# A change to a kernel

A Trainium2 kernel in raw Bass. Each change is traced through the code before it is run; then its result is given, and at the end why.

## The inputs

From the reference program:

~~~python
D_MODEL = 1024
BATCH = 1
SEQ = 256
DEPTH = 2
N_EVEN = (DEPTH + 1) // 2
N_ODD = DEPTH // 2
DN_ALPHA = (2.0 * DEPTH) ** 0.25
DN_BETA = (8.0 * DEPTH) ** -0.25
LN_EPS = 1e-5
NEG = -1e30
Q_BLOCK = 128
GM_WIDTH = D_MODEL // 2
GM_GROUPS = 4
GM_GROUP_DIM = GM_WIDTH // GM_GROUPS
GM_CHUNK = 128
MLA_HEADS = 8
MLA_NOPE = 64
MLA_ROPE = 32
MLA_V = 64
MLA_Q_RANK = D_MODEL // 4
MLA_KV_RANK = D_MODEL // 8
ROPE_BASE = 10000.0
AB_IN = 2 * GM_WIDTH + MLA_Q_RANK + MLA_KV_RANK + MLA_ROPE
AB_MIX = GM_WIDTH + MLA_HEADS * MLA_V
AB_SPLITS = (GM_WIDTH, 2 * GM_WIDTH, 2 * GM_WIDTH + MLA_Q_RANK,
             2 * GM_WIDTH + MLA_Q_RANK + MLA_KV_RANK)
NSA_HEADS = 16
NSA_GROUPS = 2
NSA_HPG = NSA_HEADS // NSA_GROUPS
NSA_DH = 64
NSA_CMP_LEN = 32
NSA_CMP_STRIDE = 16
NSA_CMP_HIDDEN = 256
NSA_SEL_LEN = 64
NSA_TOPK = 8
NSA_SEL_QBLOCK = 64
NSA_WINDOW = 512
NSA_BRANCHES = 3
NSA_KV = NSA_GROUPS * NSA_DH
C_MIX = NSA_HEADS * NSA_DH
NSA_FORCE = 1e4
MOE_GROUPS = 4
TOP_K = 2
def setup_inputs(seed=0):
    out = dict(first_inputs(seed))
    for name, value in second_inputs(seed + 1).items():
        if name != "x":
            out[name + "_2"] = value
    return out
def setup_inputs(seed=0):
    import zlib
    import numpy as np
    out = dict(_drawn_inputs(seed))
    spreads = {}
    factors = {'ab_gm_ln_b': 3.218,
     'ab_mla_q_norm': 4.335,
     'c_gate_b': 2.726,
     'mlstm_b_i_2': 45.608,
     'mlstm_norm_w_2': 3.019,
     'norm_xattn_w_2': 8.0,
     'norm_mem_w_2': 3.113,
     'norm_final_w_2': 8.411}
    for name, (base, spread) in spreads.items():
        noise = np.random.default_rng([zlib.crc32(name.encode()), seed]).standard_normal(out[name].shape)
        drawn = base * np.exp(spread * noise) if base else spread * noise
        out[name] = __import__('jax').numpy.asarray(drawn.astype(out[name].dtype))
    for name, factor in factors.items():
        out[name] = (out[name] * factor).astype(out[name].dtype)
    return out
~~~

## The kernel

This version passes the check below. Parts that the changes do not touch are left out, as marked.

~~~python
import math
from contextlib import ExitStack
import numpy as np
import concourse.bass as bass
from concourse import mybir
F32 = mybir.dt.float32
F32R = mybir.dt.float32r
I32 = mybir.dt.int32
U32 = mybir.dt.uint32
ALU = mybir.AluOpType
ACT = mybir.ActivationFunctionType
AX_X = mybir.AxisListType.X
P = 128
TOK = 256
TT = TOK // P
D = 1024
KD = D // P
# ... lines 18 to 23 left out
LN_EPS = 1e-5
RMS_EPS = 1e-6
class Signal:
    def __init__(self, sem):
        self.sem, self.count, self.base = sem, 0, 0
    def up(self, n=1):
        self.count += n
        return self.sem, n
    def at(self, n):
        assert n > 0
        return self.sem, self.base + n
# ... lines 35 to 37 left out
    def __init__(self, core):
        self.nc = core.nc
        self.buf, self.lows = core.sb_twice("weight_ring", [P, RING, SLOT])
        self.spare, self.highs = core.sb_twice("weights_high", [P, HIGHS, SLOT])
        self.full = [core.new_sem(f"weights_full_{i}") for i in range(RING)]
        self.used = core.new_sem("weights_used")
        self.high_ready, self.split_ready = core.new_sem("high_parts_ready"), core.new_sem("weights_split")
        self.loaded = [0] * RING
        self.tiles = 0
        self.split_tiles = []
        self.plan = []
    def view(self, n, kt, cols):
        return self.buf[:, n % RING, 0:kt * cols].rearrange("p (k n) -> p k n", k=kt)
    def low(self, n, kt, cols):
        return self.lows[:, n % RING, 0:kt * cols].rearrange("p (k n) -> p k n", k=kt)
    def high(self, s, kt, cols):
        return self.highs[:, s % HIGHS, 0:kt * cols].rearrange("p (k n) -> p k n", k=kt)
# ... lines 55 to 68 left out
    def __init__(self, ring, n, kt, cols, landed, s):
        self.ring, self.n, self.landed, self.s = ring, n, landed, s
        self.split_by = set()
        self.whole = ring.view(n, kt, cols)
        if s is not None:
            self.high, self.low = ring.high(s, kt, cols), ring.low(n, kt, cols)
# ... lines 75 to 97 left out
class Core:
    def __init__(self, nc, ctx):
        self.nc, self.ctx = nc, ctx
        self.signals = {}
        self.order = []
        self.ended = {True: 0, False: 0}
        self.own_products = 0
        self.names = {}
    def sb(self, name, shape, dt=F32, ctx=None):
        times = self.names[name] = self.names.get(name, 0) + 1
        return (ctx or self.ctx).enter_context(
            self.nc.sbuf_tensor(name if times == 1 else f"{name}_{times}", shape, dt))
# ... lines 110 to 115 left out
    def new_sem(self, name):
        return self.ctx.enter_context(self.nc.semaphore(name))
    def sig(self, name):
        if name not in self.signals:
            self.signals[name] = Signal(self.new_sem(name))
        return self.signals[name]
# ... lines 122 to 160 left out
    c.ident = c.sb("ident", [P, P])
    c.tri01 = c.sb("tri01", [P, P])
    c.ones = c.sb("ones", [P, P])
    c.S, c.S_rounded = c.sb_twice("scores", [P, 2, 8, TOK])
# ... lines 165 to 169 left out
    c.stats, c.rstd = c.sb("norm_stats", [P, 4, 8, 2]), c.sb("norm_rstd", [P, 4, 8, 1])
# ... lines 171 to 180 left out
    c.psum = c.ctx.enter_context(nc.psum_tensor("psum", [P, 8, 512], F32))
# ... lines 182 to 207 left out
    landed = c.sig(name)
# ... lines 209 to 213 left out
    landed = c.sig("params_landed")
# ... lines 215 to 223 left out
    turned, copied = c.sig(f"{name}_turned"), {"act": c.sig(f"{name}_copied_act"), "dve": c.sig(f"{name}_copied_dve"),
                                              "both": c.sig("turned_split")}
    high = c.sig("turned_high")
# ... lines 227 to 281 left out
    stats = c.stats
# ... lines 283 to 341 left out
    summed, rooted, ready = c.sig(f"squares_summed_{j}"), c.sig(f"rms_root_{j}"), c.sig(f"rms_diagonal_{j}")
# ... lines 343 to 370 left out
def rms_columns(c, parts, join=True):
    nc = c.nc
    turned, high, done = c.sig("rms_turned"), c.sig("rms_high"), c.sig("rms_split")
# ... lines 374 to 400 left out
def rms_steps(c, src, gain, y, landed, ready, junk):
    nc = c.nc
    summed, rooted, done = c.sig("squares_summed_0"), c.sig("rms_root_0"), c.sig("rms_diagonal_0")
# ... lines 404 to 426 left out
def half_norm_steps(c, h, gain, landed, ready):
    nc = c.nc
    summed, rooted, done = c.sig("squares_summed_0"), c.sig("rms_root_0"), c.sig("rms_diagonal_0")
# ... lines 430 to 459 left out
def column_steps(c, j, y, dst, banks, first):
    nc = c.nc
    turned, high, done = c.sig("rms_turned"), c.sig("rms_high"), c.sig("rms_split")
# ... lines 463 to 477 left out
class Job:
    def __init__(self, xT, w, n0, width, who, take):
        self.xT, self.w, self.n0, self.width, self.who, self.take = xT, w, n0, width, who, take
        self.split = isinstance(xT, tuple)
        self.tiles = None
# ... lines 483 to 488 left out
        self.tiles = [c.ring.next(src[:, k:k + self.per], self.split) for k in range(0, self.kt, self.per)]
# ... lines 490 to 510 left out
class RowsLater(Rows):
    def __init__(self, xT, w, n0, width, who, take, ready):
        super().__init__(xT, w, n0, width, who, take)
        self.columns_ready = ready
# ... lines 515 to 541 left out
class Own:
    def __init__(self, fill, who, take):
        self.fill, self.who, self.take, self.tiles = fill, who, take, []
# ... lines 545 to 551 left out
class Spatial:
    def __init__(self, src, who, take):
        self.src, self.who, self.take, self.tiles = src, who, take, None
# ... lines 555 to 566 left out
class Step:
    def __init__(self, who, run):
        self.who, self.run = who, run
def split(eng, name, tiles):
    for tile in tiles:
        if tile.s is not None and name not in tile.split_by:
# ... lines 573 to 586 left out
def projection(c, jobs, join=True, then=None):
# ... lines 588 to 590 left out
    tiles = [tile for job in jobs for tile in job.tiles] + (then() if then else [])
# ... lines 592 to 625 left out
def attention(c, batches, n, dv, q, k, v, out, scale, bias, paired=True, causal=True, gated=None, join=True, ahead=(), weight=None, then=None, between={}, third=None, idle=0, begin=None):
# ... lines 627 to 631 left out
    S = c.S[:, :, :, :].rearrange("p a (h b) t -> p (a h) b t", h=2)
    neg_max, row_sum = (x[:, :, :].rearrange("p a (h b) -> p (a h) b", h=2) for x in (c.neg_max, c.row_sum))
    scored, scaled, maxed = c.sig("scores_ready"), c.sig("scores_scaled"), c.sig("maxima_ready")
    probs, turned, copied = c.sig("probs_ready"), c.sig("probs_turned"), c.sig("turned_probs_copied")
    pv_group, written = c.sig("pv_group_done"), c.sig("outputs_written")
# ... lines 637 to 643 left out
    for u, (j, h) in enumerate(units):
        blocks = [(i, s) for i in range(4) for s in range(kts[j])]
# ... lines 646 to 652 left out
    def _(pe):
# ... lines 654 to 662 left out
        def turn(g):
            u, blocks = groups[g]
# ... lines 665 to 671 left out
        def pv(g):
            u, blocks = groups[g]
# ... lines 674 to 678 left out
            for a, (i, s) in enumerate(blocks):
                at = i * dv
                wide = v(b, 4 * h + i, s)
                last = nc.tensor.matmul(c.psum[:, 6 + u % 2, at:at + P], PT[g % PTS][:, a * P:(a + 1) * P],
                                        wide, start=(s == 0), stop=(s == kts[j] - 1))
# ... lines 684 to 705 left out
    def _(act):
# ... lines 707 to 719 left out
        LEAD = 2
        made = 0 if gated is None else len(groups)
# ... lines 722 to 726 left out
        made = exps_to(last_group[0])
        for u in range(len(units)):
            for g in of_unit[u]:
# ... lines 730 to 733 left out
                made = exps_to(g + 1 + LEAD)
# ... lines 735 to 823 left out
def post_norm(c, columns=True):
    done = c.sig("rows_normed")
    landed = c.sig("norm_params_landed").now()
# ... lines 827 to 844 left out
def norm_in_columns(c, halves_seen=1, rows_later=False):
# ... lines 846 to 849 left out
    landed = c.sig("norm_params_landed").now()
    have_var, have_root, have_scale = c.sig("router_norm_variance"), c.sig("router_norm_root"), c.sig("router_norm_scale")
    normed_act, normed_dve, turned = c.sig("router_rows_normed_act"), c.sig("router_rows_normed_dve"), c.sig("router_rows_turned")
# ... lines 853 to 855 left out
    def _(pe):
        idle_products(c, pe, 10 if halves_seen else 15, 4)
        for g in range(KD // 2):
# ... lines 859 to 865 left out
            last.then_inc(*turned.up())
# ... lines 867 to 869 left out
    def _(act):
        act.wait_ge(*have_var.at(1))
        nc.scalar.activation(rstd, var, ACT.Sqrt).then_inc(*have_root.up())
# ... lines 873 to 875 left out
        act.wait_ge(*landed)
        for k in range(KD):
            if k not in ROUTER_DVE:
                act.wait_ge(*turned.at(k // 2 + 1))
# ... lines 880 to 885 left out
    def _(dve):
# ... lines 887 to 892 left out
        nc.vector.tensor_scalar(var, c.stats[:, 0, 0:TT, 1:2], LN_EPS, None, ALU.add).then_inc(*have_var.up())
        dve.wait_ge(*landed)
# ... lines 895 to 904 left out
        for k in ROUTER_DVE:
            dve.wait_ge(*turned.at(k // 2 + 1))
# ... lines 907 to 928 left out
def ab_mixer(c, cat, ctx, ahead):
    nc, arg = c.nc, c.arg
    sb = lambda name, shape, dt=F32: c.sb("ab_" + name, shape, dt, ctx)
    half = MLA_ROPE // 2
    u, v = sb("u", [P, TT, GM_W]), sb("v", [P, TT, GM_W])
    low = sb("low", [P, TT, MLA_QR + MLA_KVR + MLA_ROPE])
# ... lines 935 to 956 left out
    parts = ((0, MLA_QR), (MLA_QR, MLA_QR + MLA_KVR))
    low_var, low_rstd = c.var[:, 1:3, 0:TT, :], c.rstd[:, 1:3, 0:TT, :]
# ... lines 959 to 966 stand in the diff
    c3 = float(np.float32(two_pi - c1 - c2))
    big = float(1.5 * 2 ** 23)
# ... lines 969 to 976 left out
    def low_stats(dve):
        dve.drain()
        for i, (a, b) in enumerate(parts):
            for t in range(TT):
# ... lines 981 to 990 stand in the diff
        dve.drain()
        for t in range(TT):
# ... lines 993 to 1004 left out
        nc.vector.tensor_scalar(both, both, pi_low, -pi_low, ALU.min, ALU.max).then_inc(*angles.up())
    def make_trig(act):
# ... lines 1007 to 1013 stand in the diff
            for t in range(TT):
                nc.vector.scalar_tensor_tensor(lown[:, t, a:b], low[:, t, a:b], c.rstd[:, 1 + i, t, :], low_g[:, a:b], ALU.mult, ALU.mult)
        dve.drain().then_inc(*low_normed.up())
    def turn_low(pe, banks):
        pe.wait_ge(*low_normed.at(1))
        for k in range(3):
            for t in range(TT):
                at = (k % 2) * TOK + t * P
                last = nc.tensor.transpose(banks[:, k // 2, at:at + P], lown[:, t, k * P:(k + 1) * P], c.ident[:, :])
        return last
    def v_stats(dve):
        dve.wait_ge(*taken_act.at(1))
        for t in range(TT):
            nc.vector.bn_stats(c.bn[:, t, 0, :], v[:, t, :])
        dve.drain()
# ... lines 1029 to 1043 stand in the diff
        dve.drain().then_inc(*v_normed.up())
    def rotate_key(dve):
        dve.wait_ge(*trig_ready.at(1))
# ... lines 1047 to 1064 left out
    def mix(pe, banks):
        pe.wait_ge(*v_normed.at(1))
# ... lines 1067 to 1109 left out
NSA_H, NSA_G, NSA_D = 16, 2, 64
NSA_HPG = NSA_H // NSA_G
CMP_LEN, CMP_STRIDE, CMP_HID = 32, 16, 256
# ... lines 1113 to 1116 left out
def nsa_mixer(c, cat, ctx, ahead):
    nc, arg = c.nc, c.arg
    sb = lambda name, shape, dt=F32: c.sb("c_" + name, shape, dt, ctx)
# ... lines 1120 to 1123 left out
    block_rows = sb("blocks", [P, CMP_LEN * at_j + P])
    blocks = block_rows[:, 0:CMP_LEN * at_j].rearrange("p (i j g n) -> p i j g n", i=2, j=CMP_LEN // 2, g=NSA_G)
# ... lines 1126 to 1168 left out
    at = lambda i: C_MIX + i * NSA_KV
# ... lines 1170 to 1177 left out
    high = c.sig("input_high")
# ... lines 1179 to 1181 left out
    built, hidden, squashed, compressed = c.sig("blocks_built"), c.sig("cmp_hidden"), c.sig("cmp_squashed"), c.sig("cmp_ready")
# ... lines 1183 to 1255 left out
    turned, copied, out_ready, valued = c.sig("cmp_turned"), c.sig("cmp_copied"), c.sig("cmp_out"), c.sig("cmp_values")
# ... lines 1257 to 1333 left out
        at = (branch + 1) * 16 + g * 8 + 4 * h
# ... lines 1335 to 1337 left out
        at = slice(g * 512 + h * 256, g * 512 + (h + 1) * 256)
# ... lines 1339 to 1347 left out
CH = 256
def claim_stream(c, n, gate, up, down):
    ring = c.ring
    p0, s0, loaded0 = ring.tiles, len(ring.split_tiles), list(ring.loaded)
# ... lines 1352 to 1358 left out
def stream_ffn(c, n, start, then, ctx):
    nc, ring = c.nc, c.ring
    y = c.x
    squashed = c.sb("ffn_squashed", [P, 2, 2 * TOK], ctx=ctx)
    hidden, hidden_low = c.sb_twice("ffn_hidden", [P, 2, 2, TOK], ctx)
    hidden_high = c.sb("ffn_hidden_high", [P, 2, 2, TOK], F32R, ctx=ctx)
    gate_squashed, hidden_ready, added = c.sig("gate_squashed"), c.sig("hidden_ready"), c.sig("chunk_added")
    columns = c.sig("rms_split")
    p0, loaded0, s0 = start
# ... lines 1368 to 1374 left out
    def gate_tile(j):
# ... lines 1376 to 1378 left out
    def down_tile(j):
        return p0 + 2 + 3 * j + (2 if j < n - 1 else 0)
# ... lines 1381 to 1400 left out
        high, low = ring.high(s0 + tile - p0, 2, D), ring.low(tile, 2, D)
# ... lines 1402 to 1519 left out
class SplitExpert:
    def __init__(self, c, p0, per, chunks, xg, squashed, hidden, outT, landed, used):
        self.c, self.p0, self.per, self.chunks, self.xg, self.outT = c, p0, per, chunks, xg, outT
        self.landed, self.used = landed, used
        self.s0 = len(c.ring.split_tiles)
        assert (3 * chunks) % HIGHS == 0
        self.squashed, self.hidden = squashed, hidden
        flat = c.xT[:, :, :].rearrange("p k t -> p (k t)")
        self.wide_gate, self.wide_up = (flat[:, a:a + D].rearrange("p (k n) -> p k n", k=KD) for a in (0, D))
        self.wide_down = c.S[:, 1, :, :].rearrange("p k t -> p (k t)")[:, 0:D].rearrange("p (k n) -> p k n", k=KD)
        parts = c.S_rounded[:, 1, :, :].rearrange("p k (a s) -> p a k s", a=2)
        self.xh, self.xl = parts[:, 0], parts[:, 1]
        flat = c.xl[:, :, :].rearrange("p k t -> p (k t)")
        self.hh, self.hl = (flat[:, a:a + 512].rearrange("p (j m s) -> p j m s", j=2, m=2) for a in (0, 512))
        self.rows = c.xT[:, :, :].rearrange("p k t -> p (k t)")[:, 1024:2048]
        self.window_low, self.turned = c.sig("window_low_ready"), c.sig("hidden_turned")
        self.hidden_high, self.hidden_low = c.sig("hidden_high_ready"), c.sig("hidden_low_ready")
        self.rows_act, self.rows_dve, self.rows_turned = c.sig("rows_taken_act"), c.sig("rows_taken_dve"), c.sig("output_turned")
        self.windowed, self.half_made = c.sig("split_window_high"), c.sig("output_half_made")
        self.halves = (self.turned, self.hidden_high, self.hidden_low, self.half_made)
        self.base = {x: x.count for x in self.halves + (self.window_low, self.windowed, self.rows_act, self.rows_dve, self.rows_turned)}
        self.base[c.sig("hidden_ready")], self.base[c.sig("gate_squashed")] = c.sig("hidden_ready").count + 1, c.sig("gate_squashed").count
# ... lines 1542 to 1550 left out
    def up(self, j):
        return self.gate(j) + 1
# ... lines 1553 to 1560 left out
        psum = c.psum
# ... lines 1562 to 1611 left out
    def high(self, act, q, i):
        ring = self.c.ring
        self.landed(act, self.p0 + q, i)
        before = q - HIGHS if q >= HIGHS else q - HIGHS + 3 * self.chunks - self.per
        act.wait_ge(ring.used, self.per * i + (self.p0 + before + 1))
        self.c.nc.scalar.activation(ring.high(self.s0 + q, 1, SLOT), ring.view(self.p0 + q, 1, SLOT), ACT.Copy).then_inc(ring.high_ready, 1)
    def low(self, dve, q, i):
        ring = self.c.ring
        dve.wait_ge(ring.high_ready, 3 * self.chunks * i + (self.s0 + q + 1))
        self.c.nc.vector.tensor_tensor(ring.low(self.p0 + q, 1, SLOT), ring.view(self.p0 + q, 1, SLOT),
                                       ring.high(self.s0 + q, 1, SLOT).bitcast(F32), ALU.subtract).then_inc(ring.split_ready, 1)
    EARLY = 2
    def order(self, split, squash, part, next_split):
        last = self.chunks - 1
# ... lines 1626 to 1650 left out
    def scalar(self, act, i, gate_squashed, next_window):
# ... lines 1652 to 1663 left out
        nc.scalar.activation(self.rows[:, 0:512], c.psum[:, 4, :], ACT.Copy).then_inc(self.rows_act.sem, 1)
        if next_window:
            self.high(act, self.up(0), i + 1)
    def vector(self, dve, i, o, hidden_ready, gate_squashed, written, next_window):
        c, nc = self.c, self.c.nc
        def combine(j):
            self.used(dve, self.p0 + self.up(j), i)
            dve.wait_ge(*self.half(gate_squashed, 2 * j + 1, i))
            nc.vector.tensor_tensor(self.hidden[:, j % 2, 0, :], self.squashed[:, j % 2, 0, :], c.psum[:, 2 + j % 2, 0:CH], ALU.mult).then_inc(hidden_ready.sem, 2)
# ... lines 1673 to 1678 left out
        nc.vector.tensor_copy(self.rows[:, 512:], c.psum[:, 5, :]).then_inc(self.rows_dve.sem, 1)
# ... lines 1680 to 1683 left out
        nc.vector.tensor_copy(self.outT[:, :, bass.ds(o, P)],
                              c.psum[:, 6:8, :].rearrange("p b (k s) -> p (b k) s", k=4)).then_inc(written.sem, 1)
    def wide_tensor(self, pe, i, xw, spare):
        c, nc = self.c, self.c.nc
        psum = c.psum
        pe.drain().then_inc(self.rows_turned.sem, 1)
        with pe.Fori(0, 2 * self.chunks) as h:
# ... lines 1691 to 1694 left out
            last.then_inc(self.turned.sem, 1)
# ... lines 1696 to 1700 left out
    def wide_scalar(self, act, i, o, xw, written, hidden_ready, gate_squashed, next_window, spare):
        c, nc, ring, chunks = self.c, self.c.nc, self.c.ring, self.chunks
        act.wait_ge(written.sem, written.base + 1 + i)
# ... lines 1704 to 1707 left out
        for j in range(chunks):
# ... lines 1709 to 1712 left out
            for m in range(2):
                h = 2 * j + m
                if h > 0:
                    act.wait_ge(*self.half(hidden_ready, h - 1, i))
# ... lines 1717 to 1720 left out
                if m == 1:
                    act.drain().then_inc(ring.used, 2 if j == 0 else 3 if j < chunks - 1 else 4 + spare)
                act.wait_ge(*self.half(self.turned, h, i))
                nc.scalar.activation(self.squashed[:, 0, 0, :], c.psum[:, 0, 0:TOK], ACT.Silu).then_inc(gate_squashed.sem, 1)
        act.wait_ge(*self.half(hidden_ready, 2 * chunks - 1, i))
# ... lines 1726 to 1729 left out
    def wide_vector(self, dve, i, o, hidden_ready, gate_squashed, written, next_window):
# ... lines 1731 to 1735 left out
        dve.wait_ge(*self.nth(self.windowed, 1, i, 1))
# ... lines 1737 to 1739 left out
        made = c.psum[:, 4:8, :].rearrange("p b (m t) -> p (b m) t", m=2)
        def hidden_half(h):
            dve.wait_ge(*self.half(gate_squashed, h, i))
            nc.vector.tensor_tensor(self.hidden[:, 0, 0, :], self.squashed[:, 0, 0, :], c.psum[:, 2, 0:TOK], ALU.mult).then_inc(self.hidden_low.sem, 1)
            dve.wait_ge(*self.half(self.half_made, h, i))
        hidden_half(0)
        nc.vector.tensor_copy(sums, made).then_inc(hidden_ready.sem, 1)
        with dve.Fori(1, 2 * chunks) as h:
            hidden_half(h)
            nc.vector.tensor_tensor(sums, sums, made, ALU.add).then_inc(hidden_ready.sem, 1)
        dve.drain().then_inc(written.sem, 1)
# ... lines 1751 to 1754 left out
    def half(self, signal, h, i):
        first = 2 * self.chunks * i + self.base[signal] + 1
        return signal.sem, h + first
# ... lines 1758 to 1765 stand in the diff
        assert 2 * unroll % HIGHS == 0 and unroll % 2 == 0
        self.x = c.S_rounded[:, 0, :, :].rearrange("p k t -> p (k t)").rearrange("p (b k s) -> p b k s", b=2, k=KD)
        self.wide_x = c.S[:, 1, :, :]
        flat = c.xT[:, :, :].rearrange("p k t -> p (k t)")
        self.rows = flat[:, 0:1024].rearrange("p (b f) -> p b f", b=2)
# ... lines 1771 to 1785 stand in the diff
            x.count += each * self.n
        for x in range(self.n):
            self.c.ring.split_tiles += [self.gate_tile(x), self.gate_tile(x) + 1]
    def of(self, signal, x, i, part=None):
        each = self.each[signal]
        return signal.sem, each * self.unroll * i + (self.base[signal] + each * x + (each if part is None else part))
    def parts(self, x, a):
        tile = self.gate_tile(x) + a
        return self.c.ring.high(self.s0 + 2 * x + a, KD, CH), self.c.ring.low(tile, KD, CH)
    def load_count(self, eng, x, i):
        return eng.value_load(self.cnt[0:1, bass.ds(x + self.unroll * i, 1)], min_val=0, max_val=TOK)
    def by_width(self, eng, x, i, small, wide, count=None):
        if count is None:
            count = self.load_count(eng, x, i)
        with eng.If(count < self.W + 1):
            small()
        with eng.Else():
            wide()
    def offset(self, eng, x, i):
        return eng.value_load(self.off[0:1, bass.ds(x + self.unroll * i, 1)], min_val=0, max_val=SLOTS)
    def wait_split(self, eng, x, a, i):
        eng.wait_ge(self.c.ring.split_ready, 2 * self.unroll * i + (self.s0 + 2 * x + a + 1))
    def products(self, x, a):
        psum, (high, low) = self.c.psum, self.parts(x, a)
        for k in range(KD):
            for w in (high, low):
                last = self.c.nc.tensor.matmul(psum[:, x % 2, a * CH:(a + 1) * CH], self.x[:, x % 2, k, :], w[:, k, :],
                                               start=(k == 0 and w is high), stop=(k == KD - 1 and w is low))
        return last
    def first(self, pe, x):
# ... lines 1816 to 1836 stand in the diff
        pe.wait_ge(*self.of(self.hidden_ready, x, 0))
        if x >= 2:
            pe.wait_ge(*self.of(self.written, x - 2, 0))
        self.landed(pe, self.down_tile(x), 0)
        wt = self.c.ring.view(self.down_tile(x), 2, D)
        for k in range(KD):
            for m in range(2):
                last = nc.tensor.matmul(psum[:, 4 + 2 * (x % 2) + k // 4, (k % 4) * P:(k % 4 + 1) * P], wt[:, m, k * P:(k + 1) * P],
                                        self.hidden[:, x % 2, m, :], start=(m == 0 and k % 4 == 0), stop=(m == 1), skip_group_check=True)
        last.then_inc(self.c.ring.used, 1)
    def wide_first(self, pe, x):
        nc, psum = self.c.nc, self.c.psum
        pe.wait_ge(*self.of(self.wide_act, x, 0, 1))
        pe.wait_ge(*self.of(self.wide_dve, x, 0, 1))
# ... lines 1851 to 1857 left out
        pe.wait_ge(*self.of(self.wide_dve, x, 0))
    def wide_third(self, pe, x):
        nc, psum = self.c.nc, self.c.psum
        if x >= 1:
            pe.wait_ge(*self.of(self.written, x - 1, 0))
# ... lines 1863 to 1869 left out
        pe.wait_ge(*self.of(self.written, x, 0))
# ... lines 1871 to 1883 left out
    def high(self, act, x, a, i):
        ring, s = self.c.ring, self.s0 + 2 * x + a
        self.landed(act, self.gate_tile(x) + a, i)
        back = 2 * x + a - HIGHS
        if back >= 0:
            y, b = back // 2, back % 2
            if b:
                self.used(act, self.gate_tile(y) + 1, i)
            else:
                act.wait_ge(*self.of(self.gate_made, y, i))
        elif s >= HIGHS:
            act.wait_ge(ring.used, ring.split_tiles[s - HIGHS] + 1)
        self.c.nc.scalar.activation(ring.high(s, 1, SLOT), ring.view(self.gate_tile(x) + a, 1, SLOT), ACT.Copy).then_inc(ring.high_ready, 1)
    def low(self, dve, x, a, i):
        ring, s, tile = self.c.ring, self.s0 + 2 * x + a, self.gate_tile(x) + a
        dve.wait_ge(ring.high_ready, 2 * self.unroll * i + (s + 1))
        self.c.nc.vector.tensor_tensor(ring.low(tile, 1, SLOT), ring.view(tile, 1, SLOT), ring.high(s, 1, SLOT).bitcast(F32),
                                       ALU.subtract).then_inc(ring.split_ready, 1)
    def scalar_step(self, act, x, i):
        c, nc, n = self.c, self.c.nc, self.n
        def wide_squash():
            y = x + 1
            o = self.offset(act, y, i)
            if y >= 1:
                self.used(act, self.gate_tile(y - 1) + 1, i)
            nc.scalar.activation(self.wide_x, self.xg[:, :, bass.ds(o, TOK)], ACT.Copy).then_inc(self.wide_act.sem, 1)
            self.used(act, self.gate_tile(y) + 1, i)
            nc.scalar.activation(self.wide_squashed, c.psum[:, y % 2, :].rearrange("p (m t) -> p m t", m=2), ACT.Silu).then_inc(self.wide_act.sem, 1)
        if 0 <= x + 1 < n:
            self.by_width(act, x + 1, i, lambda: act.drain().then_inc(self.wide_act.sem, 2), wide_squash)
# ... lines 1914 to 1945 stand in the diff
            self.by_width(dve, y, i, small, wide)
        def wide_combine():
            y = x + 1
            dve.wait_ge(*self.of(self.gate_made, y, i))
            self.wait_split(dve, y, 1, i)
            for a in range(2):
                high, low = self.parts(y, a)
                last = nc.vector.tensor_tensor(c.ring.view(self.gate_tile(y) + a, KD, CH), low.bitcast(F32), high.bitcast(F32), ALU.add)
            dve.drain().then_inc(self.wide_dve.sem, 1)
# ... lines 1955 to 1978 stand in the diff
            step(eng, x, 0)
            if x == -3 and after_first:
                after_first(eng)
        with eng.Fori(0, turns) as i:
            for x in range(1, 1 + self.unroll):
                step(eng, x, i)
        for x in range(1 + turns * self.unroll, self.n):
            step(eng, x, 0)
    def scalar(self, act):
# ... lines 1988 to 2008 stand in the diff
    rounded = c.sig("rows_high")
    @c.block.scalar
    def _(act):
        if ready is not None:
            act.wait_ge(*ready)
        nc.scalar.activation(high, rows, ACT.Copy).then_inc(*rounded.up())
    def leave_low(dve):
        dve.wait_ge(*rounded.now())
        nc.vector.tensor_tensor(low, rows, high.bitcast(F32), ALU.subtract).then_inc(*c.sig("rows_split").up())
    return (high, low), leave_low
def sparse_experts(c, n, chunks, unroll, narrow, rows, oh, pw, gate, up, down, outT, alpha, ctx, params=(), meanwhile=None, rows_low=None, join=True):
    nc, ring = c.nc, c.ring
    width = SLOTS + TOK
    ahead = chunks == 1
    sb = lambda name, shape, dt=F32: c.sb("e_" + name, shape, dt, ctx)
    if outT is None:
        outT = sb("outT", [P, KD, width])
    xg, xg_rounded = c.sb_twice("e_xg", [P, KD, width], ctx)
    squashed, hidden = (c.spare_x[:, a:a + 4, :].rearrange("p (a b) t -> p a b t", a=2) for a in (0, 4))
    member, place, cnt = sb("member", [P, TT, n]), sb("place", [P, TT, n]), sb("cnt", [P, n])
    off, ends, prod = sb("off", [P, n]), sb("ends", [P, n]), sb("prod", [P, TT, 2, n])
    slot = sb("slot", [P, TT, 2])
    cnt_i, off_i = sb("cnt_i", [1, n], I32), sb("off_i", [1, n], I32)
    flat = outT[:, :, :].rearrange("p k s -> p (k s)")
    G = c.ring.highs[:, (len(ring.split_tiles) + 2) % HIGHS, 0:TT * SLOTS].rearrange("p (t s) -> p t s", t=TT)
    GW = flat[:, 3072:4096].rearrange("p (t s) -> p t s", t=TT)
    iota_i, iota = flat[:, 4096:4608].bitcast(I32), flat[:, 4608:5120]
    part = flat[:, 5120:6144].rearrange("p (t s) -> p t s", t=TT)
# ... lines 2037 to 2043 stand in the diff
    pw, weigh, weights = pw
    joined, ranked, iotas, matrices = c.sig("members_ready"), c.sig("ranks_ready"), c.sig("slot_iota_ready"), c.sig("matrices_ready")
# ... lines 2046 to 2050 left out
    def _(pool):
        c.pool(nc.gpsimd.iota(iota_i, pattern=[[1, SLOTS]], base=0, channel_multiplier=0))
        nc.gpsimd.tensor_copy(iota, iota_i).then_inc(*iotas.up())
        nc.gpsimd.memset(xg[:, :, SLOTS:], 0.0)
        if params:
            pool.wait_ge(*c.sig("rows_normed").now())
            pool.wait_ge(*c.sig("router_columns_act").now())
    if params:
        load_ahead(c, "norm_params_landed", params)
# ... lines 2060 to 2067 stand in the diff
        weights(dve)
        dve.wait_ge(*iotas.at(1))
        dve.wait_ge(*ranked.at(1))
        c.dve(nc.vector.tensor_copy(cnt[:, :], c.psum[:, 2, 0:n]))
        c.dve(nc.vector.tensor_tensor_scan(ends[:, :], c.ones[:, 0:n], cnt[:, :], 0.0, ALU.mult, ALU.add))
        c.dve(nc.vector.tensor_tensor(off[:, :], ends[:, :], cnt[:, :], ALU.subtract))
        for t in range(TT):
            last = nc.vector.scalar_tensor_tensor(place[:, t, :], c.psum[:, t, 0:n], -1.0, off[:, :], ALU.add, ALU.add)
# ... lines 2076 to 2121 left out
    hidden_ready, written = c.sig("hidden_ready"), c.sig("expert_written")
    xw = c.S
    per = 3 if ahead else -(-3 * chunks // RING) * RING
    spare = per - 3 * chunks
    assert per * unroll % RING == 0
    p0 = ring.tiles
# ... lines 2128 to 2132 left out
    def gate_tile(x, j=0):
# ... lines 2134 to 2136 left out
    def down_tile(x, j=0):
        if ahead:
            return p0 + 2 + 3 * x + (2 if x < n - 1 else 0)
        return p0 + x * per + 2 + 3 * j + (2 if j < chunks - 1 else 0)
# ... lines 2141 to 2147 left out
    def landed(pe, tile, i):
        q = tile % RING
        sem, count = full(tile)
        pe.wait_ge(sem, turn_loads[q] * i + count)
    def used(eng, tile, i):
        eng.wait_ge(ring.used, (per * unroll) * i + (tile + 1))
    def nth(signal, k, i, step):
        return signal.sem, step * i + (signal.base + 1 + k)
    def by_width(eng, x, i, body):
        e = x + unroll * i
        count = eng.value_load(cnt_i[0:1, bass.ds(e, 1)], min_val=0, max_val=TOK)
        with eng.If(count < narrow + 1):
            body(narrow)
        with eng.Else():
            body(TOK)
# ... lines 2163 to 2169 stand in the diff
        small.high(act, 0, a, 0) if ahead else way.high(act, a, 0)
    def first_low(dve, a):
        small.low(dve, 0, a, 0) if ahead else way.low(dve, a, 0)
    @c.block.scalar
    def _(act):
        act.wait_ge(*spread_turned.now())
        nc.scalar.activation(spread[:, 0:2, :].rearrange("p s t -> p (s t)"), c.psum[:, 6, :], ACT.Copy).then_inc(spread_act.sem, 1)
# ... lines 2177 to 2213 left out
    def split_streams():
        wide_x = xw[:, 0, :, :]
        @c.block.tensor
        def _(pe):
            for e in range(n):
                by_width(pe, 0, e, lambda w: way.tensor(pe, e, lambda: pe.wait_ge(*nth(written, e, 0, 0)), spare) if w == narrow
# ... lines 2220 to 2230 left out
        def _(dve):
            nc.vector.memset(outT[:, 0, 0:1], 0.0).then_inc(written.sem, 1)
            nc.vector.memset(hidden[:, 0, 0, 0:1], 0.0).then_inc(hidden_ready.sem, 1)
# ... lines 2234 to 2306 left out
    sb = lambda name, shape, dt=F32: c.sb(f"r{layer}_" + name, shape, dt, ctx)
# ... lines 2308 to 2318 left out
    sb = lambda name, shape, dt=F32: c.sb(f"r{layer}_" + name, shape, dt, ctx)
# ... lines 2320 to 2414 left out
def pre_norm(c, gain, idle):
    junk = c.S[:, 1, :, :].rearrange("p k t -> p (k t)").rearrange("p (t d) -> p t d", t=TT)
    nc, blocks = c.nc, {"pe": c.block.tensor, "act": c.block.scalar, "dve": c.block.vector}
# ... lines 2418 to 2437 left out
        job.tiles, job.kt, job.per, job.ready = other.tiles, other.kt, other.per, other.ready
def hybrid_buffers(c, layer, ctx):
    arg = c.arg
    sb = lambda name, shape, dt=F32: c.sb(f"h{layer}_" + name, shape, dt, ctx)
    NT = 2 * ML_W // P
    flat, at = c.S[:, :, :, :].rearrange("p a b t -> p (a b t)"), 0
# ... lines 2444 to 2638 left out
def hybrid_tail(c, cat, cf, vo, norm_w, ln_w, ln_b, conv_done, fox_written):
# ... lines 2640 to 2646 left out
    turned, squared, summed, rooted = c.sig("conv_turned"), c.sig("heads_squared"), c.sig("variances_ready"), c.sig("variance_roots")
    normed, made, mixed = c.sig("conv_normed"), c.sig("conv_squashed"), c.sig("heads_mixed")
    columns, high, low = c.sig("columns_turned"), c.sig("columns_high"), c.sig("columns_low")
    order = (4, 6, 2, 0)
    ready = {4: None, 6: None, 2: made, 0: mixed}
    scaled, copied, written = (c.sig(x).now() for x in ("scores_scaled", "turned_probs_copied", "outputs_written"))
# ... lines 2653 to 2726 left out
def cross_attention(c, layer, before, after):
    nc, arg = c.nc, c.arg
    with ExitStack() as ctx:
        sb = lambda name, shape, dt=F32: c.sb(f"x{layer}_" + name, shape, dt, ctx)
        rows, mem = sb("rows", [P, TT, D]), sb("mem", [P, TT, D])
# ... lines 2732 to 2767 left out
        written, copied, scaled = (c.sig(x).now() for x in ("outputs_written", "turned_probs_copied", "scores_scaled"))
# ... lines 2769 to 2774 left out
        turned = c.sig("turned_split").now()
# ... lines 2776 to 2781 left out
        landed, taken = c.sig("gain_landed").now(), c.sig("results_taken_dve")
# ... lines 2783 to 2791 left out
    rows = lambda v: (lambda j: v.rearrange("(c k p) n -> c p k n", p=P, k=2)[bass.ds(j, 1)].rearrange("a p k f -> (a p) k f"))
# ... lines 2793 to 2802 left out
        sb = lambda name, shape, dt=F32: c.sb("f_" + name, shape, dt, ctx)
# ... lines 2804 to 2809 left out
        outT = sb("outT", [P, KD, SLOTS + TOK])
        rows = outT[:, :, :].rearrange("p k s -> p (k s)")[:, 0:TT * D].rearrange("p (t d) -> p t d", t=TT)
# ... lines 2812 to 2926 left out
    added, landed = c.sig("chunk_added"), c.sig("gain_landed").now()
    summed, rooted, ready = c.sig("squares_summed_0"), c.sig("rms_root_0"), c.sig("rms_diagonal_0")
# ... lines 2929 to 3064 left out
~~~

## The check

Each version is built for the chip and then run in the instruction-level simulator with its race detector on. The run must end, and the outputs must be finite and agree with the reference within bounds. A version can fail by a data race, a semaphore race, a deadlock, NaN or inf, wrong values, a read of memory that it has not written, or a refusal by the build. The simulator fills memory that was never written with NaN and refuses most reads of bytes that still belong to an earlier tile.

## Change 1, to the kernel above

~~~diff
--- before.py
+++ after.py
@@ -959,8 +959,8 @@
     v_var, v_rstd = c.var[:, 0, 0:TT, :], c.rstd[:, 0, 0:TT, :]
     taken_act, taken_dve = c.sig("results_taken_act"), c.sig("results_taken_dve")
     angles, trig_ready, queries_rotated = c.sig("angles_ready"), c.sig("trig_ready"), c.sig("queries_rotated")
-    low_summed, low_rooted, low_normed = c.sig("low_variances"), c.sig("low_roots"), c.sig("low_rows_normed")
-    v_summed, v_rooted, v_normed = c.sig("spatial_variances"), c.sig("spatial_roots"), c.sig("spatial_rows_normed")
+    summed, rooted = c.sig("variances_ready"), c.sig("variance_roots")
+    low_normed, v_normed = c.sig("low_rows_normed"), c.sig("spatial_rows_normed")
     two_pi = 2 * math.pi
     c1 = 6.28125
     c2 = float(np.float32(round((two_pi - c1) * 2 ** 20) / 2 ** 20))
@@ -981,10 +981,10 @@
                 nc.vector.tensor_tensor_reduce(lown[:, t, a:b], low[:, t, a:b], low[:, t, a:b], 1.0 / (b - a), 0.0, ALU.mult,
                                                ALU.add, c.stats[:, 1 + i, t, 1:2])
         dve.drain()
-        nc.vector.tensor_scalar(low_var, c.stats[:, 1:3, 0:TT, 1:2], LN_EPS, None, ALU.add).then_inc(*low_summed.up())
+        nc.vector.tensor_scalar(low_var, c.stats[:, 1:3, 0:TT, 1:2], LN_EPS, None, ALU.add).then_inc(*summed.up())
     def low_root(act):
-        act.wait_ge(*low_summed.at(1))
-        nc.scalar.activation(low_rstd, low_var, ACT.Sqrt).then_inc(*low_rooted.up())
+        act.wait_ge(*summed.at(1))
+        nc.scalar.activation(low_rstd, low_var, ACT.Sqrt).then_inc(*rooted.up())
     def make_angles(dve):
         dve.wait_ge(*c.sig("mixer_params_landed").now())
         c.dve(nc.vector.tensor_copy(pos[:, :], pos_i[:, :]))
@@ -1007,7 +1007,7 @@
         act.wait_ge(*angles.at(1))
         nc.scalar.activation(trig[:, :, :, :], ang[:, :, :, :], ACT.Sin).then_inc(*trig_ready.up())
     def low_finish(dve):
-        dve.wait_ge(*low_rooted.at(1))
+        dve.wait_ge(*rooted.at(1))
         inverse_root(c, low_rstd, low_var, c.newton[:, 0:4, :].rearrange("p (j n) a -> p j n a", j=2))
         dve.wait_ge(*c.sig("mixer_params_landed").now())
         for i, (a, b) in enumerate(parts):
@@ -1029,15 +1029,15 @@
         for t in range(TT):
             nc.vector.bn_aggr(c.stats[:, 0, t, :], c.bn[:, t, 0, :])
         dve.drain()
-        nc.vector.tensor_scalar(v_var, c.stats[:, 0, 0:TT, 1:2], LN_EPS, None, ALU.add).then_inc(*v_summed.up())
+        nc.vector.tensor_scalar(v_var, c.stats[:, 0, 0:TT, 1:2], LN_EPS, None, ALU.add).then_inc(*summed.up())
         dve.wait_ge(*c.sig("mixer_params_landed").now())
         for t in range(TT):
             nc.vector.scalar_tensor_tensor(v[:, t, :], v[:, t, :], c.stats[:, 0, t, 0:1], gm_g[:, :], ALU.subtract, ALU.mult)
     def v_root(act):
-        act.wait_ge(*v_summed.at(1))
-        nc.scalar.activation(v_rstd, v_var, ACT.Sqrt).then_inc(*v_rooted.up())
+        act.wait_ge(*summed.at(2))
+        nc.scalar.activation(v_rstd, v_var, ACT.Sqrt).then_inc(*rooted.up())
     def v_finish(dve):
-        dve.wait_ge(*v_rooted.at(1))
+        dve.wait_ge(*rooted.at(2))
         inverse_root(c, v_rstd, v_var, c.newton[:, 0:TT, :])
         for t in range(TT):
             nc.vector.scalar_tensor_tensor(v[:, t, :], v[:, t, :], c.rstd[:, 0, t, :], gm_b[:, :], ALU.mult, ALU.add)
@@ -1758,8 +1758,8 @@
 SLOTS = 2 * TOK
 class SmallExperts:
     W = 64
-    def __init__(self, c, p0, n, unroll, xg, outT, twice, tiles, landed, used, cnt, off):
-        self.c, self.p0, self.n, self.unroll, self.xg, self.outT, self.twice = c, p0, n, unroll, xg, outT, twice
+    def __init__(self, c, p0, n, unroll, xg, outT, tiles, landed, used, cnt, off):
+        self.c, self.p0, self.n, self.unroll, self.xg, self.outT = c, p0, n, unroll, xg, outT
         self.gate_tile, self.down_tile = tiles
         self.landed, self.used, self.cnt, self.off = landed, used, cnt, off
         self.s0 = len(c.ring.split_tiles)
@@ -1771,15 +1771,16 @@
         self.wide_hidden = flat[:, 1024:2048].rearrange("p (b m t) -> p b m t", b=2, m=2)
         spare = c.spare_x[:, :, :].rearrange("p k t -> p (k t)")
         self.hidden = spare[:, 0:512].rearrange("p (b m s) -> p b m s", b=2, m=2)
-        self.squashed = spare[:, 512:640].rearrange("p (m s) -> p m s", m=2)
         self.primed = spare[:, 640:642]
+        self.squashed_rows, self.hidden_rows = spare[0:self.W, 1536:1792], spare[:, 1792:2048]
         self.wide_squashed = spare[:, 1024:1536].rearrange("p (m t) -> p m t", m=2)
         self.windowed, self.window_low = c.sig("small_window_high"), c.sig("small_window_low")
-        self.gate_made, self.rows_taken, self.turned = c.sig("small_gate_made"), c.sig("small_rows_taken"), c.sig("small_turned")
-        self.squash_done, self.hidden_ready, self.written = c.sig("small_squashed"), c.sig("small_hidden"), c.sig("small_written")
+        self.gate_made, self.lows_taken, self.rows_summed = c.sig("small_gate_made"), c.sig("small_lows_taken"), c.sig("small_rows_summed")
+        self.squash_done, self.rows_ready, self.turned = c.sig("small_squashed"), c.sig("small_hidden_rows"), c.sig("small_turned")
+        self.hidden_ready, self.written = c.sig("small_hidden"), c.sig("small_written")
         self.wide_act, self.wide_dve = c.sig("wide_slots_act"), c.sig("wide_slots_dve")
-        self.each = {self.windowed: 1, self.window_low: 1, self.gate_made: 1, self.rows_taken: 1, self.turned: 1,
-                     self.squash_done: 1, self.hidden_ready: 1, self.written: 1, self.wide_act: 2, self.wide_dve: 2}
+        self.each = {self.windowed: 1, self.window_low: 1, self.gate_made: 1, self.lows_taken: 1, self.rows_summed: 1,
+                     self.rows_ready: 1, self.turned: 1, self.squash_done: 1, self.hidden_ready: 1, self.written: 1, self.wide_act: 2, self.wide_dve: 2}
         self.base = {x: x.count for x in self.each}
     def count(self):
         for x, each in self.each.items():
@@ -1816,21 +1817,18 @@
         pe.wait_ge(*self.of(self.window_low, x, 0))
         self.wait_split(pe, x, 0, 0)
         if x >= 2:
-            pe.wait_ge(*self.of(self.rows_taken, x - 2, 0))
+            pe.wait_ge(*self.of(self.rows_summed, x - 2, 0))
         self.products(x, 0).then_inc(self.gate_made.sem, 1)
     def second(self, pe, x):
         self.wait_split(pe, x, 1, 0)
         self.products(x, 1).then_inc(self.c.ring.used, 2)
     def turn(self, pe, x):
-        nc, psum = self.c.nc, self.c.psum
-        pe.wait_ge(*self.of(self.rows_taken, x, 0))
+        pe.wait_ge(*self.of(self.rows_ready, x, 0))
         if x >= 2:
             pe.wait_ge(*self.of(self.hidden_ready, x - 2, 0))
-        blocks = self.rows[:, x % 2, :].rearrange("s (a f m) -> s a m f", a=2, m=2)
-        for a in range(2):
-            for m in range(2):
-                at = (2 * a + m) * self.W
-                last = nc.tensor.matmul(psum[:, 2 + x % 2, at:at + self.W], blocks[:, a, m, :], self.twice, start=True, stop=True)
+        blocks = self.hidden_rows.rearrange("s (f m) -> s m f", m=2)
+        for m in range(2):
+            last = self.c.nc.tensor.transpose(self.c.psum[:, 2 + x % 2, m * P:(m + 1) * P], blocks[:, m, :], self.c.ident[:, :])
         last.then_inc(self.turned.sem, 1)
     def third(self, pe, x):
         nc, psum = self.c.nc, self.c.psum
@@ -1914,32 +1912,38 @@
         if x >= 0:
             nc.scalar.activation(self.primed[:, x % 2:x % 2 + 1], c.ones[:, 0:1], ACT.Silu)
             act.wait_ge(*self.of(self.turned, x, i))
-            if x >= 1:
-                act.wait_ge(*self.of(self.hidden_ready, x - 1, i))
-            nc.scalar.activation(self.squashed, c.psum[:, 2 + x % 2, 0:2 * self.W].rearrange("p (m s) -> p m s", m=2),
-                                 ACT.Silu).then_inc(self.squash_done.sem, 1)
+            nc.scalar.activation(self.hidden[:, x % 2, :, 0:self.W], c.psum[:, 2 + x % 2, 0:2 * P].rearrange("p (m s) -> p m s", m=2)[:, :, 0:self.W],
+                                 ACT.Copy).then_inc(self.hidden_ready.sem, 1)
         if 0 < x + 2 < n:
             self.high(act, x + 2, 1, i)
         if 0 <= x + 1 < n:
             self.used(act, self.gate_tile(x + 1) + 1, i)
-            nc.scalar.activation(self.rows[:, (x + 1) % 2, :], c.psum[:, (x + 1) % 2, :], ACT.Copy).then_inc(self.rows_taken.sem, 1)
+            nc.scalar.activation(self.rows[0:self.W, (x + 1) % 2, :], c.psum[self.W:, (x + 1) % 2, :], ACT.Copy).then_inc(self.lows_taken.sem, 1)
         if x + 3 < n:
-            if x + 3 > 0:
-                self.high(act, x + 3, 0, i)
             o = self.offset(act, x + 3, i)
             if x + 1 >= 0:
                 self.used(act, self.gate_tile(x + 1) + 1, i)
             nc.scalar.activation(self.x[:, (x + 3) % 2, :, 0:self.W], self.xg[:, :, bass.ds(o, self.W)],
                                  ACT.Copy).then_inc(self.windowed.sem, 1)
+            if x + 3 > 0:
+                self.high(act, x + 3, 0, i)
+        if 0 <= x + 1 < n:
+            act.wait_ge(*self.of(self.rows_summed, x + 1, i))
+            nc.scalar.activation(self.squashed_rows, self.rows[0:self.W, (x + 1) % 2, 0:CH], ACT.Silu).then_inc(self.squash_done.sem, 1)
     def vector_step(self, dve, x, i):
         c, nc, n = self.c, self.c.nc, self.n
         def write(y):
             o = self.offset(dve, y, i)
+            def last_written():
+                if y >= 1:
+                    dve.wait_ge(*self.of(self.written, y - 1, i))
             def small():
+                last_written()
                 self.used(dve, self.down_tile(y), i)
                 made = c.psum[:, 4 + 2 * (y % 2):6 + 2 * (y % 2), :].rearrange("p b (k s) -> p (b k) s", k=4)
                 nc.vector.tensor_copy(self.outT[:, :, bass.ds(o, self.W)], made[:, :, 0:self.W]).then_inc(self.written.sem, 1)
             def wide():
+                last_written()
                 self.used(dve, self.down_tile(y), i)
                 nc.vector.tensor_copy(self.outT[:, :, bass.ds(o, TOK)],
                                       c.psum[:, 4:8, :].rearrange("p b (k s) -> p (b k) s", k=2)).then_inc(self.written.sem, 1)
@@ -1955,24 +1959,27 @@
             dve.wait_ge(*self.of(self.wide_act, y, i))
             nc.vector.tensor_tensor(self.wide_hidden[:, y % 2], self.wide_squashed, c.psum[:, 2 + y % 2, :].rearrange("p (m t) -> p m t", m=2),
                                     ALU.mult).then_inc(self.wide_dve.sem, 1)
-        if x >= 1:
-            write(x - 1)
         if 0 <= x + 1 < n:
             self.by_width(dve, x + 1, i, lambda: dve.drain().then_inc(self.wide_dve.sem, 2), wide_combine)
-        if x >= 0:
-            dve.wait_ge(*self.of(self.squash_done, x, i))
-            nc.vector.tensor_tensor(self.hidden[:, x % 2, :, 0:self.W], self.squashed,
-                                    c.psum[:, 2 + x % 2, 2 * self.W:4 * self.W].rearrange("p (m s) -> p m s", m=2),
-                                    ALU.mult).then_inc(self.hidden_ready.sem, 1)
         if 0 < x + 2 < n:
             self.low(dve, x + 2, 1, i)
+        if 0 <= x + 1 < n:
+            rows = self.rows[0:self.W, (x + 1) % 2, :]
+            dve.wait_ge(*self.of(self.lows_taken, x + 1, i))
+            nc.vector.tensor_tensor(rows, c.psum[0:self.W, (x + 1) % 2, :], rows, ALU.add).then_inc(self.rows_summed.sem, 1)
         if x + 3 < n:
-            if x + 3 > 0:
-                self.low(dve, x + 3, 0, i)
             o = self.offset(dve, x + 3, i)
             dve.wait_ge(*self.of(self.windowed, x + 3, i))
             nc.vector.tensor_tensor(self.x[:, (x + 3) % 2, :, self.W:], self.xg[:, :, bass.ds(o, self.W)],
                                     self.x[:, (x + 3) % 2, :, 0:self.W].bitcast(F32), ALU.subtract).then_inc(self.window_low.sem, 1)
+        if 0 <= x + 1 < n:
+            dve.wait_ge(*self.of(self.squash_done, x + 1, i))
+            nc.vector.tensor_tensor(self.hidden_rows[0:self.W, :], self.squashed_rows, self.rows[0:self.W, (x + 1) % 2, CH:],
+                                    ALU.mult).then_inc(self.rows_ready.sem, 1)
+        if 0 < x + 3 < n:
+            self.low(dve, x + 3, 0, i)
+        if x >= 0:
+            write(x)
     def steps(self, eng, step, after_first=None):
         turns = (self.n - 4) // self.unroll
         for x in range(-3, 1):
@@ -1988,21 +1995,9 @@
         self.steps(act, self.scalar_step)
     def vector(self, dve, after_first):
         self.c.nc.vector.memset(self.hidden, 0.0)
+        self.c.nc.vector.memset(self.hidden_rows, 0.0)
         dve.drain()
         self.steps(dve, self.vector_step, after_first)
-        self.vector_end(dve)
-    def vector_end(self, dve):
-        n, c = self.n, self.c
-        o = self.offset(dve, n - 1, 0)
-        made = c.psum[:, 4 + 2 * ((n - 1) % 2):6 + 2 * ((n - 1) % 2), :].rearrange("p b (k s) -> p (b k) s", k=4)
-        def small():
-            self.used(dve, self.down_tile(n - 1), 0)
-            c.nc.vector.tensor_copy(self.outT[:, :, bass.ds(o, self.W)], made[:, :, 0:self.W]).then_inc(self.written.sem, 1)
-        def wide():
-            self.used(dve, self.down_tile(n - 1), 0)
-            c.nc.vector.tensor_copy(self.outT[:, :, bass.ds(o, TOK)],
-                                    c.psum[:, 4:8, :].rearrange("p b (k s) -> p (b k) s", k=2)).then_inc(self.written.sem, 1)
-        self.by_width(dve, n - 1, 0, small, wide)
 def split_rows(c, rows, ready=None):
     nc = c.nc
     high, low = (c.S_rounded[:, a, :, :].rearrange("p k t -> p (k t)").rearrange("p (t d) -> p t d", t=TT) for a in range(2))
@@ -2037,7 +2032,6 @@
     spread = c.PT_rounded[:, :, :].rearrange("p a b -> p (a b)").rearrange("p (s t) -> p s t", t=TOK)
     slot_w = sb("slot_w", [P, SLOTS // P])
     if ahead:
-        twice = sb("twice", [P, SmallExperts.W])
         picked = [x.rearrange("p t (q k) -> p t k q", k=KD) for x in rows]
     else:
         picked = [x.rearrange("p t (k q) -> p t k q", k=KD) for x in rows]
@@ -2060,8 +2054,6 @@
     @c.block.vector
     def _(dve):
         nc.vector.tensor_tensor(member[:, :, :], oh[:, :, 0, :], oh[:, :, 1, :], ALU.add).then_inc(*joined.up())
-        if ahead:
-            nc.vector.tensor_tensor(twice[:, :], c.ident[:, 0:SmallExperts.W], c.ident[:, SmallExperts.W:], ALU.add)
         weigh(dve)
         if rows_low:
             rows_low(dve)
@@ -2163,7 +2155,7 @@
     def offset(eng, x, i):
         return eng.value_load(off_i[0:1, bass.ds(x + unroll * i, 1)], min_val=0, max_val=SLOTS)
     if ahead:
-        small = SmallExperts(c, p0, n, unroll, xg, outT, twice[:, :], (gate_tile, down_tile), landed, used, cnt_i, off_i)
+        small = SmallExperts(c, p0, n, unroll, xg, outT, (gate_tile, down_tile), landed, used, cnt_i, off_i)
     else:
         way = SplitExpert(c, p0, per, chunks, xg, squashed, hidden, outT, landed, used)
     def first_high(act, a):
~~~

### Trace

1. The diff in order.
 - `ab_mixer`: the pairs `low_summed`/`v_summed` and `low_rooted`/`v_rooted` become one `summed` ("variances_ready") and one `rooted` ("variance_roots"); low uses `at(1)`, v uses `at(2)`.
 - `SmallExperts.__init__`: `twice` goes; `squashed_rows` = spare[0:64, 1536:1792] and `hidden_rows` = spare[:, 1792:2048] appear; `lows_taken`, `rows_summed`, `rows_ready` replace `rows_taken`.
 - `first` waits for `rows_summed(x-2)`; `turn` becomes two 128x128 transposes into bank 2+x%2.
 - `scalar_step`: ACT copies the turned block to `hidden`, copies PSUM rows 64:128 to `rows[0:64]`, makes the Silu on rows; the window copy moves ahead of `high(x+3, 0)`.
 - `vector_step`: sum of rows, product into `hidden_rows`, `low(x+3, 0)` later, `write(x)` at the end, with a wait on `written(y-1)`.
 - `vector` clears `hidden_rows`; `vector_end` goes; `twice` goes from `sparse_experts`.

2. Can the merged semaphores satisfy the wrong wait? Both increments of `summed` are by DVE and both of `rooted` by ACT. With low first, `summed` runs base+1, base+2, and `v_root` waits for base+2. VectorE and ScalarE queues are strict FIFO (the Trainium skill, PSUM page), so the first increment is low's if low is issued first. The step list that fixes that order is left out; definition order (low_stats, low_root, low_finish, v_stats, v_root, v_finish) agrees. `hybrid_tail` also names "variances_ready"; `at` adds `base`, whose update is left out. Nothing printed contradicts it.

3. Layout of the sum. `products` puts window highs on partitions 0:64 and lows on 64:128 of bank x%2, gate in columns 0:256 and up in 256:512. ACT reads `c.psum[self.W:, ...]` (64 partitions) and writes `rows[0:self.W]`. DVE adds `c.psum[0:self.W]` to rows: one PSUM input and one SBUF input, both starting at partition 0, so the limit of one PSUM tensor input holds. Silu takes 0:CH and the product takes CH:512. This is the sum `twice` formed, moved before the nonlinearity exactly as before.

4. Layout of the turn. `hidden_rows` columns are (f m), so `blocks[:, m, :]` steps 2 and has 128 columns; the transpose gives [f, s] at m*128. The old code used the same (f m) split. Columns 0:64 of each m are copied to `hidden[:, x%2, :, 0:64]`; columns 64:128 come from partitions 64:128 of `hidden_rows`, which the new memset zeroes. So who writes those bytes first? `memset(self.hidden_rows, 0.0)` then `dve.drain()`, and PE reads only after `rows_ready`, a later DVE increment. The read is initialised.

5. New space. spare is 8*256 = 2048 columns. hidden is 0:512, primed 640:642, wide_squashed 1024:1536, squashed_rows 1536:1792, hidden_rows 1792:2048. No overlap. Older readers of `spare_x` stand in left-out code; the old memset of columns 0:512 stood at the same place, and DVE has waited on `ranked` by then, a PE increment.

6. Is `rows[x%2]` overwritten early? At step x=1 ACT writes rows slot 0 for expert 2; expert 0's readers are DVE's sum (in place), ACT's own Silu and DVE's product. ACT has waited `turned(1)`, which follows `rows_ready(1)`, which follows the product of 0 on DVE; that product waited `squash_done(0)`. At step 0 slot 1 is fresh. Closed, and the same for a middle trip.

7. Are the single buffers `squashed_rows` and `hidden_rows` overwritten early? At step x ACT writes squashed_rows(x+1) after `turned(x)`, which implies product x is done. DVE writes hidden_rows(x+1) after `squash_done(x+1)`, which ACT issues after `turned(x)`, so PE has read hidden_rows(x). At x=-1 there is no predecessor. Ordered.

8. `hidden[x%2]` now has ACT as writer; the reader to beat is `third(x-2)`. The removed DVE path had `write` ahead of it. ACT at step x-1 waited `used(gate_tile(x)+1)`. From `down_tile` = p0+3x+4, gates 1 and 2 are at p0+2 and p0+5; for x=2 the wait is used >= p0+7, which includes tile p0+4, the down tile of expert 0. So `third(0)` is complete before ACT writes slot 0. The memset of `hidden` by DVE precedes through `rows_ready`.

9. PSUM. Bank x%2: PE finishes at `used`, ACT reads, then DVE after `lows_taken`, then `first(x+2)` after `rows_summed(x)`. Bank 2+x%2: PE writes, ACT reads after `turned(x)`, `turn(x+2)` waits for `hidden_ready(x)`. A wide expert x+1 writes bank 2+(x+1)%2 only after `wide_act` part 1, which ACT gives at step x, after its read of hidden(x-1) at step x-1. The small path on a wide expert then works on finite leftovers whose result is not used. No same-bank overlap of two engines found.

10. Window. The ACT copy of `self.x[(x+3)%2]` still follows `used(gate_tile(x+1)+1)`; DVE's low half follows `windowed`. `high_ready` order stays (x+2,1), (x+3,0), and DVE's lows keep that order, so the count s+1 still names its part.

11. Deadlock? DVE ends step x with `used(down_tile(x))`. `third(x)` needs `hidden_ready(x)` (ACT step x), `written(x-2)` (earlier), and seconds up to x+1, whose splits came at step x-1. Even if PE puts `first(x+2)`, or `turn(x+1)` before `third(x)`, their DVE inputs (low(x+2,0) at step x-1, rows_ready(x+1) in step x) precede `write(x)`. A wide expert makes PE wait for `written(x)`; DVE reaches that write after step-x work which needs PE only through `second(x+1)`, tile order below down x. The new dependence is Silu(x+1) behind `high(x+3, 0)`; that tile is about p0+3x+8 and could matter with a ring of four or fewer slots if `turn(x+1)` precedes `third(x)`. RING and the PE step list are left out, so no cycle is shown.

12. Writes. Step 0 writes expert 0, the loop x=1..unroll writes its own, and the tail ends at x = n-1, replacing `vector_end`. `last_written` for y=1 waits base+1, already issued by DVE; overlapping `outT` windows are thus ordered.

13. In sum, every new access has a chain: the riskiest is ACT's write to `hidden`, closed by `used(gate_tile(x)+1)` at the step before. Residual risk lies in the unprinted order in `ab_mixer`, the ring size and old readers of `spare_x`. The forecast is a pass.

Verdict before the run: it passes the check (chance of passing: 77 in 100).

### Result

The version passed the check. It also gave the right result on a Trainium2 chip.

## Why change 1 passed

A near version failed with a data race:

~~~text
RaceCondition: Single-core race (core 0)
WRITE(e_outT) without proper synchronization with prior op WRITE(e_outT) which is DVE instruction #422, but this WRITE is only synchronized with DVE instructions through #421.
Prior Instruction I-7683 : DVE TensorCopy out=[dt.float32@e_outT_set:R[DVE_tmp_7686][[6144, 128], [768, 8], [1, 64]]] in=[dt.float32@psum_set+2048:[[4096, 128], [128, 8], [1, 64]]]  update:S[small_written]++1
Current Instruction I-7717 : DVE TensorCopy out=[dt.float32@e_outT_set:R[DVE_tmp_7720][[6144, 128], [768, 8], [1, 64]]] in=[dt.float32@psum_set+3072:[[4096, 128], [128, 8], [1, 64]]]  update:S[small_written]++1
~~~

From that version to this one:

~~~diff
--- before.py
+++ after.py
@@ -1935,9 +1935,14 @@
         def write(y):
             o = self.offset(dve, y, i)
+            def last_written():
+                if y >= 1:
+                    dve.wait_ge(*self.of(self.written, y - 1, i))
             def small():
+                last_written()
                 self.used(dve, self.down_tile(y), i)
                 made = c.psum[:, 4 + 2 * (y % 2):6 + 2 * (y % 2), :].rearrange("p b (k s) -> p (b k) s", k=4)
                 nc.vector.tensor_copy(self.outT[:, :, bass.ds(o, self.W)], made[:, :, 0:self.W]).then_inc(self.written.sem, 1)
             def wide():
+                last_written()
                 self.used(dve, self.down_tile(y), i)
                 nc.vector.tensor_copy(self.outT[:, :, bass.ds(o, TOK)],
~~~

The tightest place is consecutive `write(y)` calls. Each small write puts 64 columns at a runtime offset `o`, so an expert with fewer than 64 rows overlaps the next expert's window.

In the earlier kernel the DVE product that raised `hidden_ready` stood after `write(x - 1)`. `used(down_tile(x))` followed `third(x)`, which waited for that product, so it also covered the earlier write; this held for `vector_end` too. Now ACT raises `hidden_ready`, through `turned(x)` and `rows_ready(x)`, and the DVE product behind `rows_ready(x)` precedes `write(x - 1)`.

In a middle step, DVE's wait on `squash_done(x + 1)` follows its own later `rows_summed(x + 1)`, which still covers the old write. In the last step those blocks are skipped, so nothing stands between the two writes but `used(down_tile(n - 1))`.

The message fits: the prior `WRITE(e_outT)` is DVE instruction #422, and the current one is synchronized only through #421, likely that `rows_ready` product. The operands begin at 2048 and 3072, banks 4 and 6, so an even expert precedes an odd one; the pair is likely n-2 and n-1. `last_written()` waits for `written(y - 1)` in both branches. The rule is the message's: queue order alone did not order two DVE writes.

The trace in hindsight. The forecast was right. Step 12 decided it: it says `last_written` leaves overlapping `outT` windows ordered, and its recounted wait for y=1, base+1, is right. It did not show why no other wait serves the last pair, and step 13 named `hidden` as the riskiest access instead.

Step 11 is false in "needs PE only through `second(x+1)`": ACT waits for `turned(x)` before it raises `lows_taken(x+1)`, so DVE's step x also needs `turn(x)`.

The order in `ab_mixer` (2), old readers of `spare_x` (5), and RING with the PE step list (11) rested on left-out lines. The pass settles those doubts for this build.

To carry over. When a change moves the signal that a later write waits on to another engine, check whether that wait still covers the same engine's previous overlapping write, especially in the last step, where neighbouring blocks are skipped.
